# A change to a kernel

A Trainium2 kernel in Tile for eight cores. Each change is traced through the code before it is run; then its result is given, and at the end why.

## The inputs

From the reference program:

~~~python
D_MODEL = 2048
BATCH = 1
SEQ = 256
DEPTH = 1
D_FF = 5504
SSD_D_INNER = 2048
SSD_HEAD_DIM = 64
SSD_HEADS = SSD_D_INNER // SSD_HEAD_DIM
SSD_GROUPS = 4
SSD_HEADS_PER_GROUP = SSD_HEADS // SSD_GROUPS
SSD_STATE = 128
SSD_CONV = 4
SSD_CHUNK = 128
SSD_CONV_DIM = SSD_D_INNER + 2 * SSD_GROUPS * SSD_STATE
S5_WIDTH = 1024
S5_GROUP_SIZE = 16
S5_GROUPS = S5_WIDTH // S5_GROUP_SIZE
S5_STATE = 64
OFF_XBC = SSD_D_INNER
OFF_DT = OFF_XBC + SSD_CONV_DIM
OFF_U = OFF_DT + SSD_HEADS
OFF_GATES = OFF_U + S5_WIDTH
IN_COLS = OFF_GATES + 2 * D_MODEL
N_ADA = 9
EPS = 1e-6
kernel_name = "hybrid_ssd_s5_gated_macaron_block"
~~~

The reference program's inputs, by name, type and shape, before any split over the cores:

~~~text
x: bfloat16 [1, 256, 2048]
c: bfloat16 [1, 2048]
w_ada: bfloat16 [1, 2048, 18432]
b_ada: bfloat16 [1, 18432]
norm_ffn1: bfloat16 [1, 2048]
w_ffn1_in: bfloat16 [1, 2048, 11008]
w_ffn1_out: bfloat16 [1, 5504, 2048]
norm_mix: bfloat16 [1, 2048]
w_in: bfloat16 [1, 2048, 10272]
conv_w: bfloat16 [1, 4, 3072]
conv_b: bfloat16 [1, 3072]
dt_bias: bfloat16 [1, 32]
a_log: bfloat16 [1, 32]
d_ssd: bfloat16 [1, 32]
ssd_norm_w: bfloat16 [1, 2048]
w_a_proj: bfloat16 [1, 2048, 2048]
s5_lambda_re: bfloat16 [1, 64, 64]
s5_lambda_im: bfloat16 [1, 64, 64]
s5_b_re: bfloat16 [1, 64, 64, 16]
s5_b_im: bfloat16 [1, 64, 64, 16]
s5_c_re: bfloat16 [1, 64, 16, 64]
s5_c_im: bfloat16 [1, 64, 16, 64]
s5_d: bfloat16 [1, 64, 16]
s5_log_dt: bfloat16 [1, 64]
w_b_glu: bfloat16 [1, 1024, 4096]
w_out: bfloat16 [1, 2048, 2048]
norm_ffn2: bfloat16 [1, 2048]
w_ffn2_in: bfloat16 [1, 2048, 11008]
w_ffn2_out: bfloat16 [1, 5504, 2048]
norm_final: bfloat16 [2048]
~~~

## The kernel

This version passes the check below. Parts that the changes do not touch are left out, as marked.

~~~python
import math
from concourse import mybir
import concourse.bass as bass
import concourse.tile as tile
BF = mybir.dt.bfloat16
F32 = mybir.dt.float32
HF = mybir.dt.float16
I32 = mybir.dt.int32
AF = mybir.ActivationFunctionType
ALU = mybir.AluOpType
AX = ("core_a", "core_b", "hbm")
D = 2048
FF = 5504
FL = 688
FP = 704
EPS = 1e-6
OFF_XBC = 2048
OFF_DT = 5120
OFF_U = 5152
OFF_G = 6176
MAGIC = 12582912.0
TWO_PI = 6.2831850
HID_S = 1.0 / 64
SND_S = 1.0 / 16
XG_S = 1.0 / 16
DEPTH = 3
def input_shard_spec():
    return {
        "w_ffn1_out": (None, AX, None),
        "w_ffn2_out": (None, AX, None),
        "w_a_proj": (None, None, AX),
        "w_out": (None, None, AX),
        "norm_ffn1": (None, AX),
        "norm_mix": (None, AX),
        "norm_ffn2": (None, AX),
        "norm_final": (AX,),
        "ssd_norm_w": (None, AX),
        "dt_bias": (None, AX),
        "a_log": (None, AX),
        "d_ssd": (None, AX),
        "s5_lambda_re": (None, AX, None),
        "s5_lambda_im": (None, AX, None),
        "s5_b_re": (None, AX, None, None),
        "s5_b_im": (None, AX, None, None),
        "s5_c_re": (None, AX, None, None),
        "s5_c_im": (None, AX, None, None),
        "s5_d": (None, AX, None),
        "s5_log_dt": (None, AX),
    }
def kernel(tc, ins, outs):
    nc = tc.nc
    out = outs[0]
    V, S, G, T = nc.vector, nc.scalar, nc.gpsimd, nc.tensor
    pid = nc.partition_id()
    pid_g = pid // 2
    def spdma(o, i):
        return nc.sync.dma_start(out=o, in_=i)
    big = []
    gate = [None]
    def wdma(o, i, after=None):
        d = nc.sync.dma_start(out=o, in_=i)
        if len(big) >= DEPTH:
            tc.add_manual_dep(d.ins, big[-DEPTH].ins.name,
                              mybir.DependencyInfo(mybir.DependencyClass.Sync, mybir.DependencyReason.DATA),
                              reason="bounded queue")
        if gate[0] is not None:
            tc.add_manual_dep(d.ins, gate[0].ins.name,
                              mybir.DependencyInfo(mybir.DependencyClass.Sync, mybir.DependencyReason.DATA),
                              reason="leave the queues to an exchange")
            gate[0] = None
        big.append(d)
        return d
# ... lines 73 to 79 left out
    ):
        def tmp(shape, dt, name, tag="tmp", bufs=5):
            return act.tile(shape, dt, name=name, tag=tag, bufs=bufs)
        def small(shape, dt, name):
            return cst.tile(shape, dt, name=name)
        def acc(name, shape=(128, 512), dt=F32):
            return psp.tile(list(shape), dt, name=name, tag="acc", bufs=5)
        def msc(name, shape=(128, 512), dt=F32):
            return psp.tile(list(shape), dt, name=name, tag="msc", bufs=3)
        RS = rcv.tile([128, 8, 2, 256], HF, name="RS")
        R1 = rcv.tile([128, 8, 2, 258], HF, name="R1")
        R2 = rcv.tile([128, 8, 2, 258], HF, name="R2")
        mods1 = rcv.tile([128, 8, 4], F32, name="mods1")
        ssg = [rcv.tile([128, 8, 2], F32, name=f"ssg{i}") for i in range(4)]
# ... lines 94 to 99 left out
        with coll as cc:
            sem_i = [0]
            def bcast(o, i, acq=None, **pat):
                s = cc.sems[sem_i[0]]
                sem_i[0] += 1
                inc = cc.remote_dma_broadcast_einops(o, i, remote_sem=s, **pat)
                cc.wait_inc(s, 16, acquire=[o if acq is None else acq])
            ident = small([128, 128], BF, "ident")
            ones_bf = small([128, 128], BF, "ones_bf")
# ... lines 109 to 130 left out
            def load_ada(m):
                ts_ = []
                for q in range(2):
                    t = wts.tile([128, 8, 256], BF, name=f"ada{m}_{q}", tag="ada", bufs=4)
                    for e in range(2):
                        wdma(t[:, 4 * e:4 * e + 4, :],
                             wadav[:, 8 * q + 4 * e:8 * q + 4 * e + 4, bass.ds(pid * 256 + 2048 * m, 256)])
                    ts_.append(t)
                return ts_
            def load_ffn_in(w, nm, hook=None):
                return list(load_ffn_in_gen(w, nm, hook))
            def load_ffn_in_gen(w, nm, hook=None):
                wv = w[0].rearrange("(k p) c -> p k c", p=128)
                for q in range(4):
                    t = wts.tile([128, 4, 1440], BF, name=f"{nm}_{q}", tag="big", bufs=6)
                    for e in range(2):
                        for ab in range(2):
                            wdma(t[:, 2 * e:2 * e + 2, 752 * ab:752 * ab + FL],
                                 wv[:, 4 * q + 2 * e:4 * q + 2 * e + 2, bass.ds(pid * FL + FF * ab, FL)])
                            if hook:
                                hook()
                    yield t
            def pad_ffn_in(ts_):
                for t in ts_:
                    tc.keep_in_program_order(V.memset(t[:, :, FL:FP], 0.0))
                    tc.keep_in_program_order(V.tensor_copy(t[:, :, 704:752], t[:, :, 1392:1440]))
            def load_ffn_out(w, nm):
                t = wts.tile([128, 6, 2048], BF, name=nm, tag="outw", bufs=1)
                if nm == "wo1":
                    G.memset(t[:, 5, :], 0.0)
                wv = w[0, 0:640, :].rearrange("(k p) c -> p k c", p=128)
                for q in range(5):
                    for e in range(2):
                        wdma(t[:, q, 1024 * e:1024 * e + 1024], wv[:, q, 1024 * e:1024 * e + 1024])
                wdma(t[0:48, 5, :], w[0, 640:688, :])
                if nm == "wo2":
                    wdma(t[48:128, 5, :], w[0, 560:640, :])
                return t
# ... lines 169 to 175 left out
            pend = []
            def prow(key, n, src):
                rowsB[key] = cur[0]
                pend.append((prB[cur[0]:cur[0] + n, :], src))
                cur[0] += n
# ... lines 181 to 215 left out
            def hook():
                for _ in range(2):
                    nxt = next(pend_i, None)
                    if nxt is not None:
                        spdma(*nxt)
# ... lines 221 to 229 left out
            def ada_mod(m):
                ps = msc(f"psm{m}", (128, 2))
                for h in range(2):
                    for k in range(16):
                        mv = T.matmul(ps[:, h:h + 1], lhsT=wada[m][k // 8][:, k % 8, 128 * h:128 * h + 128],
                                 rhs=c_act[:, k:k + 1], start=(k == 0), stop=(k == 15))
                        if h == 0 and k == 0:
                            tc.keep_in_program_order(mv)
                for h in range(2):
                    V.tensor_tensor(out=modc[:, m, h:h + 1], in0=ps[:, h:h + 1],
                                    in1=colA[:, 16 + 9 * h + m:17 + 9 * h + m], op=ALU.add)
            def gain(name, norm_col, m):
                g = small([128, 2], F32, name)
                V.scalar_tensor_tensor(out=g[:], in0=modc[:, m, :], scalar=1.0, in1=norm_col,
                                       op0=ALU.add, op1=ALU.mult)
                return g
            def ffn1_in(h, w_in, hid):
                V.memset(hid[:, 5, :], 0.0)
                pss = [(acc if j < 5 else msc)(f"pf1_{j}", (128, 2, 256)) for j in range(6)]
                def group(j, q):
                    for ab in range(2 if j < 5 else 1):
                        c0 = 752 * ab + 128 * j
                        for k in range(4 * q, 4 * q + 4):
                            T.matmul(pss[j][:, ab, :], lhsT=w_in[q][:, k % 4, c0:c0 + 128], rhs=h[:, k, :],
                                     start=(k == 0 and ab == 0), stop=(k == 15), skip_group_check=True)
                for q in range(3):
                    for j in range(5):
                        group(j, q)
                    yield
                for j in range(6):
                    if j == 5:
                        pad_ffn_in(w_in)
                        for q in range(3):
                            group(j, q)
                    group(j, 3)
                    sa = tmp([128, 256], F32, f"sa1_{j}", tag="sa", bufs=3)
                    if j < 5:
                        S.activation(out=sa[:], in_=pss[j][:, 0, :], func=AF.Silu)
                        V.scalar_tensor_tensor(out=hid[:, j, :], in0=pss[j][:, 1, :], scalar=HID_S, in1=sa[:],
                                               op0=ALU.mult, op1=ALU.mult)
                    else:
                        S.activation(out=sa[64:112, :], in_=pss[j][0:48, 0, :], func=AF.Silu)
                        V.scalar_tensor_tensor(out=hid[0:48, j, :], in0=pss[j][64:112, 0, :], scalar=HID_S,
                                               in1=sa[64:112, :], op0=ALU.mult, op1=ALU.mult)
                yield
            ssx = small([128, 2], F32, "ssx")
            junk = [tmp([128, 2048], BF, f"junk{i}") for i in range(2)]
            S.activation(out=junk[0][:], in_=xt[0][:], func=AF.Square, accum_out=ssx[:, 0:1])
            V.scalar_tensor_tensor(out=junk[1][:], in0=xt[1][:], scalar=1.0, in1=xt[1][:],
                                   op0=ALU.mult, op1=ALU.mult, accum_out=ssx[:, 1:2])
            rsx = small([128, 2], F32, "rsx")
            V.tensor_scalar(out=rsx[:], in0=ssx[:], scalar1=1.0 / D, scalar2=EPS, op0=ALU.mult, op1=ALU.add)
            G.tensor_tensor(out=rsx[:], in0=rsx[:], in1=mhalf[:, 0:2], op=ALU.pow)
            xh = [tmp([128, 2048], HF, f"xh{i}") for i in range(2)]
            for i in range(2):
                V.tensor_scalar(out=xh[i][:], in0=xt[i][:], scalar1=rsx[:, i:i + 1], scalar2=None, op0=ALU.mult)
            xnT = [tmp([128, 8, 256], HF, f"xnT{i}") for i in range(2)]
            for q in range(4):
                ps = acc(f"psx{q}", (128, 4, 256), HF)
                for kk in range(4):
                    for i in range(2):
                        k = 4 * q + kk
                        T.transpose(ps[:, kk, 128 * i:128 * i + 128], xh[i][:, 128 * k:128 * k + 128], ident_h[:])
                dst = xnT[q // 2][:, 4 * (q % 2):4 * (q % 2) + 4, :]
                if q % 2 == 0:
                    S.copy(out=dst, in_=ps[:])
                else:
                    V.tensor_copy(dst, ps[:])
            ada_mod(1)
            ada_mod(0)
            mine1 = small([128, 4], F32, "mine1")
            V.scalar_tensor_tensor(out=mine1[:, 0:2], in0=modc[:, 1, :], scalar=1.0, in1=colA[:, 34:36],
                                   op0=ALU.add, op1=ALU.mult)
            V.tensor_copy(mine1[:, 2:4], modc[:, 0, :])
            bcast(mods1[:], mine1[:], repeat="R p f -> S p R f")
            h1 = act.tile([128, 16, 256], HF, name="h1", tag="h", bufs=1)
            for k in range(16):
                r, h = k // 2, k % 2
                if h == 0:
                    V.tensor_scalar(out=h1[:, k, :], in0=xnT[k // 8][:, k % 8, :], scalar1=mods1[:, r, h:h + 1],
                                    scalar2=mods1[:, r, 2 + h:3 + h], op0=ALU.mult, op1=ALU.add)
                else:
                    S.activation(out=h1[:, k, :], in_=xnT[k // 8][:, k % 8, :], func=AF.Identity,
                                 scale=mods1[:, r, h:h + 1], bias=mods1[:, r, 2 + h:3 + h])
            hid1 = act.tile([128, 6, 256], HF, name="hid1", tag="hid", bufs=1)
            f1 = ffn1_in(h1, wf1, hid1)
            next(f1)
            xres = act.tile([128, 2, 256], F32, name="xres", tag="xf", bufs=2)
            psr = acc("psr", (128, 2, 256), BF)
            for h in range(2):
                for i in range(2):
                    T.transpose(psr[:, h, 128 * i:128 * i + 128], xsl[:, i, 128 * h:128 * h + 128], ident[:])
            V.tensor_copy(xres[:], psr[:])
            psB = msc("psB", (128, 50), BF)
            T.transpose(psB[:, 0:nB], prB[0:nB, :], ident[0:nB, 0:nB])
            colB = small([128, 50], F32, "colB")
            V.tensor_copy(colB[:, 0:nB], psB[:, 0:nB])
            def cB(key, n=1):
                return colB[:, rowsB[key]:rowsB[key] + n]
            s5r = tmp([4, 3, 128], F32, "s5r")
# ... lines 330 to 348 left out
            def s4(name):
                return small([128, 4], F32, name)
            def tt(o, a, b, op):
                V.tensor_tensor(out=o, in0=a, in1=b, op=op)
            def ts(o, a, s1, s2, o0, o1):
                V.tensor_scalar(out=o, in0=a, scalar1=s1, scalar2=s2, op0=o0, op1=o1)
            def wrap(o, a, scratch):
                ts(scratch, a, MAGIC, -MAGIC, ALU.add, ALU.add)
                tt(o, a, scratch, ALU.subtract)
# ... lines 358 to 453 left out
            KORD = [2 * r + hf for hf in range(2) for r in range(8)]
            def ffn2_tools(R, w_in):
                pf = {}
                def part(j, ab, half):
                    if half == 0:
                        pf[j, ab] = acc(f"pf2_{j}{ab}", (128, 257))
                    c0 = 752 * ab + 128 * j
                    for r in range(8):
                        k = 2 * r + half
                        T.matmul(pf[j, ab][:], lhsT=w_in[k // 4][:, k % 4, c0:c0 + 128], rhs=R[:, r, half, 0:257],
                                 start=(half == 0 and r == 0), stop=(half == 1 and r == 7))
                return pf, part
            EARLY = [(0, 0), (0, 1), (1, 0), (1, 1), (2, 0)]
            def ffn2_in(pf, part, rs_fn, w_in):
                hid = act.tile([128, 6, 256], HF, name="hid2", tag="hid", bufs=1)
# ... lines 469 to 503 left out
                return hid
            def ffn_out(tag, hid, w_out, fill=None):
                for half in range(2):
                    snd = tmp([128, 8, 256], HF, f"snd{tag}{half}")
                    pos = [acc(f"po{tag}{half}{s2}", (128, 2, 256)) for s2 in range(4)]
                    def mm(s2, e, j):
                        c0 = 256 * (2 * s2 + e) + 128 * half
                        T.matmul(pos[s2][:, e, :], lhsT=w_out[:, j, c0:c0 + 128], rhs=hid[:, j, :],
                                 start=(j == 0 and e == 0), stop=(j == 5), skip_group_check=True)
# ... lines 513 to 529 left out
                def sum_half(half):
                    ps = msc(f"pr{tag}{half}", (128, 256))
                    for r in range(8):
                        T.matmul(ps[:], lhsT=ident_h[:], rhs=RS[:, r, half, :], start=(r == 0), stop=(r == 7))
                    return ps
                return sum_half
            hg = small([128, 2], F32, "hg1")
            def fill_a():
                ada_mod(2)
                V.tensor_scalar(out=hg[:], in0=modc[:, 2, :], scalar1=0.5 / SND_S, scalar2=None, op0=ALU.mult)
# ... lines 540 to 542 left out
            wi = [wts.tile([128, 4, 1440], BF, name=f"wi_{q}", tag="big", bufs=6) for q in range(4)]
            wiv = ins["w_in"][0].rearrange("(k p) c -> p k c", p=128)
            CU, CB, CC, CX, CDT, CZ, CGA, CGB = 0, 128, 256, 384, 640, 672, 928, 1184
# ... lines 546 to 555 left out
            def load_wi(lo, hi):
                for dst, src, n in segs[lo:hi]:
                    for q in range(4):
                        wdma(wi[q][:, :, dst:dst + n], wiv[:, 4 * q:4 * q + 4, bass.ds(src, n)])
# ... lines 560 to 566 left out
            def fill1(half):
                if half == 0:
                    ada_mod(3)
            sum1 = ffn_out("1", hid1, wo1, fill1)
            def ss_cols(tag, sq):
                ps = msc(f"pss{tag}", (128, 2))
                for t in range(2):
                    for half in range(2):
                        T.matmul(ps[:, t:t + 1], lhsT=sq[:, half, 128 * t:128 * t + 128], rhs=ones_bf[:, 0:1],
                                 start=(half == 0), stop=(half == 1))
                col = small([128, 2], F32, f"ssc{tag}")
                V.tensor_copy(col[:], ps[:])
                return col
            def resid(tag, sum_half, gcol, xprev, gnext, m=None, sg=None, R=None, between=None):
                xnew = act.tile([128, 2, 256], F32, name=f"x{tag}", tag="xf", bufs=2)
                xg = act.tile([128, 2, 258], HF, name=f"xg{tag}", tag="xg", bufs=3)
                sq = act.tile([128, 2, 256], BF, name=f"sq{tag}", tag="xg", bufs=3)
# ... lines 584 to 612 left out
                def rs_fn():
                    ps = msc(f"psn{tag}", (128, 256))
                    for t in range(2):
                        T.matmul(ps[:, 128 * t:128 * t + 128], lhsT=ones_f[:], rhs=dg[:, t, :], start=True, stop=True)
                    rst = act.tile([128, 256], F32, name=f"rst{tag}", tag="f1k", bufs=2)
                    V.tensor_copy(rst[:], ps[:])
                    return rst
                return xnew, rs_fn
            G2 = gain("G2", cB("nmix", 2), 4)
            V.tensor_scalar(out=G2[:], in0=G2[:], scalar1=XG_S, scalar2=None, op0=ALU.mult)
            PROJ = [CU, CB, CC, CDT, CX, CX + 128, CZ, CZ + 128, CGA, CGA + 128, CGB, CGB + 128]
            pj = {}
            def proj_part(c0, half):
                m = 4 if c0 == CDT else 128
                if half == 0:
                    pj[c0] = acc(f"pj{c0}", (128, 257))
                for r in range(8):
                    k = 2 * r + half
                    mm = T.matmul(pj[c0][0:m, :], lhsT=wi[k // 4][:, k % 4, c0:c0 + m], rhs=R1[:, r, half, 0:257],
                                  start=(half == 0 and r == 0), stop=(half == 1 and r == 7))
                    if c0 == CU and half == 1 and r == 0:
                        gate[0] = mm
            def proj_first():
                for c0 in PROJ[0:5]:
                    proj_part(c0, 0)
            x1, rs2 = resid("1", sum1, hg, xres, G2, 3, ssg[0], R1, proj_first)
            rst2 = []
# ... lines 640 to 644 left out
            mixw = wts.tile([128, 12288], BF, name="mixw", tag="outw", bufs=1)
# ... lines 646 to 657 left out
                    wdma(t[:, 4 * e:4 * e + 4, :], tv[:, 4 * e:4 * e + 4, :])
            for m in (5, 6):
                wada[m] = load_ada(m)
            def inproj(name, c0, m=128):
                if c0 not in pj:
                    proj_part(c0, 0)
                    proj_part(c0, 1)
                ps = pj[c0]
                t = tmp([128, 256], F32, "t" + name, tag="ta", bufs=2)
                bi = tmp([128, 2], F32, "bi" + name, tag="bi", bufs=3)
                V.tensor_copy(bi[0:m, 0:1], ps[0:m, 256:257])
                V.tensor_tensor(out=t[0:m, :], in0=ps[0:m, 0:256], in1=rst2[0][0:m, :], op=ALU.mult)
                return t, bi
            tu, bi = inproj("psu", CU)
            mixb = act.tile([128, 4096], BF, name="mixb", tag="h", bufs=1)
            uT = mixb[:, 2432:2688]
            S.activation(out=uT[:], in_=tu[:], func=AF.Identity, bias=bi[:, 0:1])
            bu = tmp([128, 2, 4, 256], BF, "bu")
            for q in range(2):
                for jj in range(2):
                    ps = msc(f"psbu{q}{jj}", (128, 2, 256))
                    for e in range(2):
                        T.matmul(ps[:, e, :], lhsT=bT[:, q, 2 * jj + e, :], rhs=uT[:], start=True, stop=True)
                    S.copy(out=bu[:, q, 2 * jj:2 * jj + 2, :], in_=ps[:])
            win = tmp([128, 2, 4, 256], BF, "win")
            wt = tmp([128, 2, 4, 256], BF, "wt")
            wsc, st, s2_ = bu, win, wt
            def scan(q, j):
                V.tensor_tensor_scan(out=wsc[:, q, j, :], data0=mg[:, j:j + 1].broadcast_to([128, 256]),
                                     data1=win[:, q, j, :], initial=0.0, op0=ALU.mult, op1=ALU.add)
            s5_steps = [
                lambda: tt(win[:, 0], bu[:, 0], cosT[:], ALU.mult),
                lambda: tt(wt[:, 0], bu[:, 1], sinT[:], ALU.mult),
                lambda: tt(win[:, 0], win[:, 0], wt[:, 0], ALU.add),
                lambda: tt(win[:, 1], bu[:, 1], cosT[:], ALU.mult),
                lambda: tt(wt[:, 1], bu[:, 0], sinT[:], ALU.mult),
                lambda: tt(win[:, 1], win[:, 1], wt[:, 1], ALU.subtract),
            ]
            s5_steps += [lambda q=q, j=j: scan(q, j) for q in range(2) for j in range(4)]
            s5_steps += [
                lambda: tt(st[:, 0], wsc[:, 0], cosT[:], ALU.mult),
                lambda: tt(s2_[:, 0], wsc[:, 1], sinT[:], ALU.mult),
                lambda: tt(st[:, 0], st[:, 0], s2_[:, 0], ALU.subtract),
                lambda: tt(st[:, 1], wsc[:, 0], sinT[:], ALU.mult),
                lambda: tt(s2_[:, 1], wsc[:, 1], cosT[:], ALU.mult),
                lambda: tt(st[:, 1], st[:, 1], s2_[:, 1], ALU.add),
            ]
            s5_it = iter(s5_steps)
            def s5_go(n):
                for _ in range(n):
                    f = next(s5_it, None)
                    if f is None:
                        return
                    f()
            xpad = tmp([128, 4, 259], BF, "xpad")
            V.memset(xpad[:, :, 0:3], 0.0)
            xc = mixb[:, 0:1024].rearrange("p (i f) -> p i f", i=4)
            def conv(i, dg, bias):
                ps = msc(f"pcv{i}", (128, 256))
                for t in range(4):
                    T.matmul(ps[:], lhsT=diag[:, 4 * dg + t, :], rhs=xpad[:, i, t:t + 256], start=(t == 0), stop=(t == 3))
                S.activation(out=xc[:, i, :], in_=ps[:], func=AF.Silu, bias=bias)
            for i, (c0, dg, key) in enumerate(((CB, 2, "cbB"), (CC, 3, "cbC"), (CX, 0, "cb0"), (CX + 128, 1, "cb1"))):
                t, bi = inproj(f"psx_{i}", c0)
                S.activation(out=xpad[:, i, 3:259], in_=t[:], func=AF.Identity, bias=bi[:, 0:1])
                conv(i, dg, cB(key))
                s5_go(3)
            td, bid = inproj("psd", CDT, 4)
            V.tensor_tensor(out=bid[0:4, 1:2], in0=bid[0:4, 0:1], in1=dtbf[:], op=ALU.add)
            BT, CT = xc[:, 0, :], xc[:, 1, :]
            dtv = small([4, 256], F32, "dtv")
            S.activation(out=dtv[:], in_=td[0:4, :], func=AF.Softplus, bias=bid[0:4, 1:2])
            dav = act.tile([4, 256], F32, name="dav", tag="f1k", bufs=2)
            V.tensor_scalar(out=dav[:], in0=dtv[:], scalar1=aneg[:], scalar2=None, op0=ALU.mult)
            csv = small([4, 256], F32, "csv")
            V.tensor_tensor_scan(out=csv[:], data0=ones_f[0:4, 0:1].broadcast_to([4, 256]), data1=dav[:], initial=0.0, op0=ALU.mult, op1=ALU.add)
            psT = msc("psT", (128, 4, 4))
            for c in range(2):
                T.transpose(psT[:, c, :], csv[:, 128 * c:128 * c + 128], ident_f[0:4, 0:4])
                T.transpose(psT[:, 2 + c, :], dtv[:, 128 * c:128 * c + 128], ident_f[0:4, 0:4])
            ctc = small([128, 4, 4], F32, "ctc")
            V.tensor_copy(ctc[:], psT[:])
            zs = mixb[:, 1024:1536].rearrange("p (i f) -> p i f", i=2)
            for i in range(2):
                t, bi = inproj(f"psz{i}", CZ + 128 * i)
                S.activation(out=zs[:, i, :], in_=t[:], func=AF.Silu, bias=bi[:, 0:1])
            s5_go(4)
            psCB = msc("psCB", (128, 384))
            T.matmul(psCB[:, 0:256], lhsT=BT[:, 0:128], rhs=CT[:, 0:256], start=True, stop=True)
            T.matmul(psCB[:, 256:384], lhsT=BT[:, 128:256], rhs=CT[:, 128:256], start=True, stop=True)
            cbm = mixb[:, 2048:2432]
            V.tensor_tensor(out=cbm[:], in0=psCB[:], in1=maskf[:], op=ALU.mult)
            psXT = msc("psXT", (128, 2, 256), BF)
            for c in range(2):
                for i in range(2):
                    T.transpose(psXT[:, c, 128 * i:128 * i + 128], xc[:, 2 + i, 128 * c:128 * c + 128], ident[:])
            xdt = mixb[:, 1536:2048].rearrange("p (c h d) -> p c h d", c=2, h=4)
            for c in range(2):
                V.tensor_tensor(out=xdt[:, c], in0=psXT[:, c, :].rearrange("p (h d) -> p h d", h=4),
                                in1=ctc[:, 2 + c, :].unsqueeze(2).broadcast_to([128, 4, 64]), op=ALU.mult)
            Mt = []
            for hp in range(2):
                psS = msc(f"psS{hp}", (128, 2, 256))
                E = tmp([128, 2, 384], F32, f"E{hp}")
                for e in range(2):
                    hh = 2 * hp + e
                    T.matmul(psS[:, e, :], lhsT=ident_f[0:4, hh:hh + 1].broadcast_to([4, 128]), rhs=csv[:], start=True, stop=True)
                    V.tensor_scalar(out=E[:, e, 0:256], in0=psS[:, e, :], scalar1=ctc[:, 0, hh:hh + 1], scalar2=0.0,
                                    op0=ALU.subtract, op1=ALU.min)
                    V.tensor_scalar(out=E[:, e, 256:384], in0=psS[:, e, 128:256], scalar1=ctc[:, 1, hh:hh + 1],
                                    scalar2=0.0, op0=ALU.subtract, op1=ALU.min)
                dec = tmp([128, 2, 384], BF, f"dec{hp}")
                S.activation(out=dec[:], in_=E[:], func=AF.Exp)
                V.tensor_tensor(out=dec[:], in0=dec[:], in1=cbm[:].unsqueeze(1).broadcast_to([128, 2, 384]), op=ALU.mult)
                Mt.append(dec)
            s5_go(2)
            yw = small([128, 2, 256], BF, "yw")
            ysq = act.tile([128, 2, 256], BF, name="ysq", tag="xg", bufs=3)
            yv = act.tile([128, 2, 256], F32, name="yv", tag="f2k", bufs=1)
            for i in range(2):
                psY = msc(f"psY{i}", (128, 256))
                for e in range(2):
                    hh = 2 * i + e
                    o = psY[64 * e:64 * e + 64, :]
                    T.matmul(o, lhsT=xdt[:, 0, hh, :], rhs=Mt[i][:, e, 0:256], start=True, stop=False)
                    T.matmul(o[:, 128:256], lhsT=xdt[:, 1, hh, :], rhs=Mt[i][:, e, 256:384], start=False, stop=True)
                V.scalar_tensor_tensor(out=yv[:, i, :], in0=xc[:, 2 + i, :], scalar=dcol[:, i:i + 1], in1=psY[:],
                                       op0=ALU.mult, op1=ALU.add)
                V.tensor_tensor(out=yv[:, i, :], in0=yv[:, i, :], in1=zs[:, i, :], op=ALU.mult)
                S.activation(out=yw[:, i, :], in_=yv[:, i, :], func=AF.Copy, scale=cB("ssdn", 2)[:, i:i + 1])
                V.tensor_tensor(out=ysq[:, i, :], in0=yv[:, i, :], in1=yv[:, i, :], op=ALU.mult)
                bcast(R2[:, :, i, 0:256].bitcast(BF), yw[:, i, :], repeat="R p f -> S p R f")
            colz = ss_cols("z", ysq)
            bcast(ssg[2][:], colz[:], repeat="R p f -> S p R f")
            s5_go(100)
            psyb = msc("psyb", (128, 256))
            for q in range(2):
                for j in range(4):
                    T.matmul(psyb[:], lhsT=cT[:, q, j, :], rhs=st[:, q, j, :], start=(q == 0 and j == 0),
                             stop=(q == 1 and j == 3))
            ybv = act.tile([128, 256], F32, name="ybv", tag="f1k", bufs=2)
            V.scalar_tensor_tensor(out=ybv[:], in0=uT[:], scalar=cB("s5d"), in1=psyb[:], op0=ALU.mult, op1=ALU.add)
            gb = small([128, 256], HF, "gb")
            S.activation(out=gb[:], in_=ybv[:], func=AF.Gelu_apprx_tanh)
            gbr = RS[:, :, 0, :]
            bcast(gbr, gb[:], repeat="R p f -> S p R f")
            gt = small([128, 2, 2, 256], BF, "gt")
            for ab, c0 in ((0, CGA), (1, CGB)):
                for i in range(2):
                    t, bi = inproj(f"psg{ab}{i}", c0 + 128 * i)
                    V.tensor_scalar(out=bi[:, 1:2], in0=bi[:, 0:1], scalar1=0.5, scalar2=None, op0=ALU.mult)
                    S.activation(out=gt[:, ab, i, :], in_=t[:], func=AF.Tanh, scale=0.5, bias=bi[:, 1:2])
            wf2 += list(wf2g)
            qb = small([128, 2, 256], BF, "qb")
            for i in range(2):
                ps = acc(f"pgl{i}", (128, 2, 256))
                for ab in range(2):
                    for k in range(8):
# ... lines 816 to 828 left out
            V.tensor_scalar(out=rgc[:], in0=rgc[:], scalar1=1.0 / 512, scalar2=EPS, op0=ALU.mult, op1=ALU.add)
            rgp = small([128, 8], F32, "rgp")
            G.tensor_tensor(out=rgp[:], in0=rgc[:].rearrange("p t g -> p (t g)"), in1=mhalf[:], op=ALU.pow)
            psGT = msc("psGT", (8, 128))
            tc.keep_in_program_order(T.transpose(psGT[:], rgp[:], ident_f[:]))
            rgr = small([8, 128], F32, "rgr")
            V.tensor_copy(rgr[:], psGT[:])
            rgb = tmp([128, 4, 256], BF, "rgb")
            for gp in range(2):
# ... lines 838 to 844 left out
            yn = act.tile([128, 16, 256], HF, name="yn", tag="h", bufs=1)
# ... lines 846 to 851 left out
            m1 = act.tile([128, 2, 256], F32, name="m1", tag="f2k", bufs=1)
# ... lines 853 to 860 left out
            def sum2(i):
                ps = msc(f"pwo{i}", (128, 256))
                for k in KORD:
                    T.matmul(ps[:], lhsT=wo[:, k, 128 * i:128 * i + 128], rhs=R1[:, k // 2, k % 2, 0:256],
                             start=(k == 0), stop=(k == 15))
                return ps
# ... lines 867 to 870 left out
            def ffn2_first():
                for j, ab in EARLY:
                    part(j, ab, 0)
# ... lines 874 to 906 left out
~~~

## The check

Each version is built for the chip and then run in the instruction-level simulator with its race detector on. The run must end, and the outputs must be finite and agree with the reference within bounds. A version can fail by a data race, a semaphore race, a deadlock, NaN or inf, wrong values, a read of memory that it has not written, or a refusal by the build. The simulator fills memory that was never written with NaN and refuses most reads of bytes that still belong to an earlier tile. Tile gives a tile its slot at its first write; tiles of one tag take their slots in the order in which the code first writes them, while other ready work may be reordered; a deadlock over slots is found when the kernel is built.

## Change 1, to the kernel above

~~~diff
--- before.py
+++ after.py
@@ -24,6 +24,14 @@
 SND_S = 1.0 / 16
 XG_S = 1.0 / 16
 DEPTH = 3
+class InOrder:
+    def __init__(self, tc, eng):
+        self.tc, self.eng = tc, eng
+    def __getattr__(self, name):
+        f = getattr(self.eng, name)
+        def call(*args, **kwargs):
+            return self.tc.keep_in_program_order(f(*args, **kwargs))
+        return call
 def input_shard_spec():
     return {
         "w_ffn1_out": (None, AX, None),
@@ -50,15 +58,16 @@
 def kernel(tc, ins, outs):
     nc = tc.nc
     out = outs[0]
-    V, S, G, T = nc.vector, nc.scalar, nc.gpsimd, nc.tensor
+    V, S, G, T = (InOrder(tc, e) for e in (nc.vector, nc.scalar, nc.gpsimd, nc.tensor))
+    Q = InOrder(tc, nc.sync)
     pid = nc.partition_id()
     pid_g = pid // 2
     def spdma(o, i):
-        return nc.sync.dma_start(out=o, in_=i)
+        return Q.dma_start(out=o, in_=i)
     big = []
     gate = [None]
     def wdma(o, i, after=None):
-        d = nc.sync.dma_start(out=o, in_=i)
+        d = Q.dma_start(out=o, in_=i)
         if len(big) >= DEPTH:
             tc.add_manual_dep(d.ins, big[-DEPTH].ins.name,
                               mybir.DependencyInfo(mybir.DependencyClass.Sync, mybir.DependencyReason.DATA),
@@ -152,8 +161,8 @@
                     yield t
             def pad_ffn_in(ts_):
                 for t in ts_:
-                    tc.keep_in_program_order(V.memset(t[:, :, FL:FP], 0.0))
-                    tc.keep_in_program_order(V.tensor_copy(t[:, :, 704:752], t[:, :, 1392:1440]))
+                    V.memset(t[:, :, FL:FP], 0.0)
+                    V.tensor_copy(t[:, :, 704:752], t[:, :, 1392:1440])
             def load_ffn_out(w, nm):
                 t = wts.tile([128, 6, 2048], BF, name=nm, tag="outw", bufs=1)
                 if nm == "wo1":
@@ -231,10 +240,8 @@
                 ps = msc(f"psm{m}", (128, 2))
                 for h in range(2):
                     for k in range(16):
-                        mv = T.matmul(ps[:, h:h + 1], lhsT=wada[m][k // 8][:, k % 8, 128 * h:128 * h + 128],
+                        T.matmul(ps[:, h:h + 1], lhsT=wada[m][k // 8][:, k % 8, 128 * h:128 * h + 128],
                                  rhs=c_act[:, k:k + 1], start=(k == 0), stop=(k == 15))
-                        if h == 0 and k == 0:
-                            tc.keep_in_program_order(mv)
                 for h in range(2):
                     V.tensor_tensor(out=modc[:, m, h:h + 1], in0=ps[:, h:h + 1],
                                     in1=colA[:, 16 + 9 * h + m:17 + 9 * h + m], op=ALU.add)
@@ -245,7 +252,7 @@
                 return g
             def ffn1_in(h, w_in, hid):
                 V.memset(hid[:, 5, :], 0.0)
-                pss = [(acc if j < 5 else msc)(f"pf1_{j}", (128, 2, 256)) for j in range(6)]
+                pss = [acc(f"pf1_{j}", (128, 2, 256)) for j in range(5)]
                 def group(j, q):
                     for ab in range(2 if j < 5 else 1):
                         c0 = 752 * ab + 128 * j
@@ -259,6 +266,7 @@
                 for j in range(6):
                     if j == 5:
                         pad_ffn_in(w_in)
+                        pss.append(msc("pf1_5", (128, 2, 256)))
                         for q in range(3):
                             group(j, q)
                     group(j, 3)
@@ -280,28 +288,33 @@
             rsx = small([128, 2], F32, "rsx")
             V.tensor_scalar(out=rsx[:], in0=ssx[:], scalar1=1.0 / D, scalar2=EPS, op0=ALU.mult, op1=ALU.add)
             G.tensor_tensor(out=rsx[:], in0=rsx[:], in1=mhalf[:, 0:2], op=ALU.pow)
-            xh = [tmp([128, 2048], HF, f"xh{i}") for i in range(2)]
+            dgx = tmp([128, 2, 128], HF, "dgx", tag="dg", bufs=1)
             for i in range(2):
-                V.tensor_scalar(out=xh[i][:], in0=xt[i][:], scalar1=rsx[:, i:i + 1], scalar2=None, op0=ALU.mult)
+                V.tensor_scalar(out=dgx[:, i, :], in0=ident_f[:], scalar1=rsx[:, i:i + 1], scalar2=None, op0=ALU.mult)
+            ada_mod(1)
             xnT = [tmp([128, 8, 256], HF, f"xnT{i}") for i in range(2)]
-            for q in range(4):
-                ps = acc(f"psx{q}", (128, 4, 256), HF)
-                for kk in range(4):
+            def x_part(q):
+                ps = acc(f"psx{q}", (128, 2, 256))
+                for kk in range(2):
                     for i in range(2):
-                        k = 4 * q + kk
-                        T.transpose(ps[:, kk, 128 * i:128 * i + 128], xh[i][:, 128 * k:128 * k + 128], ident_h[:])
-                dst = xnT[q // 2][:, 4 * (q % 2):4 * (q % 2) + 4, :]
+                        k = 2 * q + kk
+                        T.matmul(ps[:, kk, 128 * i:128 * i + 128], lhsT=xt[i][:, 128 * k:128 * k + 128],
+                                 rhs=dgx[:, i, :], start=True, stop=True)
+                dst = xnT[q // 4][:, 2 * (q % 4):2 * (q % 4) + 2, :]
                 if q % 2 == 0:
                     S.copy(out=dst, in_=ps[:])
                 else:
                     V.tensor_copy(dst, ps[:])
-            ada_mod(1)
+            for q in range(5):
+                x_part(q)
             ada_mod(0)
             mine1 = small([128, 4], F32, "mine1")
             V.scalar_tensor_tensor(out=mine1[:, 0:2], in0=modc[:, 1, :], scalar=1.0, in1=colA[:, 34:36],
                                    op0=ALU.add, op1=ALU.mult)
             V.tensor_copy(mine1[:, 2:4], modc[:, 0, :])
             bcast(mods1[:], mine1[:], repeat="R p f -> S p R f")
+            for q in range(5, 8):
+                x_part(q)
             h1 = act.tile([128, 16, 256], HF, name="h1", tag="h", bufs=1)
             for k in range(16):
                 r, h = k // 2, k % 2
@@ -315,7 +328,7 @@
             f1 = ffn1_in(h1, wf1, hid1)
             next(f1)
             xres = act.tile([128, 2, 256], F32, name="xres", tag="xf", bufs=2)
-            psr = acc("psr", (128, 2, 256), BF)
+            psr = msc("psr", (128, 2, 256), BF)
             for h in range(2):
                 for i in range(2):
                     T.transpose(psr[:, h, 128 * i:128 * i + 128], xsl[:, i, 128 * h:128 * h + 128], ident[:])
@@ -620,7 +633,7 @@
                 return xnew, rs_fn
             G2 = gain("G2", cB("nmix", 2), 4)
             V.tensor_scalar(out=G2[:], in0=G2[:], scalar1=XG_S, scalar2=None, op0=ALU.mult)
-            PROJ = [CU, CB, CC, CDT, CX, CX + 128, CZ, CZ + 128, CGA, CGA + 128, CGB, CGB + 128]
+            PROJ = [CDT, CU, CB, CC, CX, CX + 128, CZ, CZ + 128, CGA, CGA + 128, CGB, CGB + 128]
             pj = {}
             def proj_part(c0, half):
                 m = 4 if c0 == CDT else 128
@@ -630,7 +643,7 @@
                     k = 2 * r + half
                     mm = T.matmul(pj[c0][0:m, :], lhsT=wi[k // 4][:, k % 4, c0:c0 + m], rhs=R1[:, r, half, 0:257],
                                   start=(half == 0 and r == 0), stop=(half == 1 and r == 7))
-                    if c0 == CU and half == 1 and r == 0:
+                    if c0 == CDT and half == 1 and r == 0:
                         gate[0] = mm
             def proj_first():
                 for c0 in PROJ[0:5]:
@@ -658,107 +671,109 @@
                     wdma(t[:, 4 * e:4 * e + 4, :], tv[:, 4 * e:4 * e + 4, :])
             for m in (5, 6):
                 wada[m] = load_ada(m)
-            def inproj(name, c0, m=128):
-                if c0 not in pj:
-                    proj_part(c0, 0)
-                    proj_part(c0, 1)
+            def evac(c0, m=128):
                 ps = pj[c0]
-                t = tmp([128, 256], F32, "t" + name, tag="ta", bufs=2)
-                bi = tmp([128, 2], F32, "bi" + name, tag="bi", bufs=3)
+                t = tmp([128, 256], F32, f"t{c0}", tag="ta", bufs=2)
+                bi = tmp([128, 2], F32, f"bi{c0}", tag="bi", bufs=3)
                 V.tensor_copy(bi[0:m, 0:1], ps[0:m, 256:257])
                 V.tensor_tensor(out=t[0:m, :], in0=ps[0:m, 0:256], in1=rst2[0][0:m, :], op=ALU.mult)
                 return t, bi
-            tu, bi = inproj("psu", CU)
+            def proj(c0):
+                proj_part(c0, 0)
+                proj_part(c0, 1)
             mixb = act.tile([128, 4096], BF, name="mixb", tag="h", bufs=1)
+            xc = mixb[:, 0:1024].rearrange("p (i f) -> p i f", i=4)
+            zs = mixb[:, 1024:1536].rearrange("p (i f) -> p i f", i=2)
+            xdt = mixb[:, 1536:2048].rearrange("p (c h d) -> p c h d", c=2, h=4)
+            cbm = mixb[:, 2048:2432]
             uT = mixb[:, 2432:2688]
-            S.activation(out=uT[:], in_=tu[:], func=AF.Identity, bias=bi[:, 0:1])
+            xpad = tmp([128, 4, 259], BF, "xpad")
             bu = tmp([128, 2, 4, 256], BF, "bu")
-            for q in range(2):
-                for jj in range(2):
-                    ps = msc(f"psbu{q}{jj}", (128, 2, 256))
-                    for e in range(2):
-                        T.matmul(ps[:, e, :], lhsT=bT[:, q, 2 * jj + e, :], rhs=uT[:], start=True, stop=True)
-                    S.copy(out=bu[:, q, 2 * jj:2 * jj + 2, :], in_=ps[:])
             win = tmp([128, 2, 4, 256], BF, "win")
             wt = tmp([128, 2, 4, 256], BF, "wt")
             wsc, st, s2_ = bu, win, wt
+            BT, CT = xc[:, 0, :], xc[:, 1, :]
+            def ev_pad(i, c0):
+                t, bi = evac(c0)
+                S.activation(out=xpad[:, i, 3:259], in_=t[:], func=AF.Identity, bias=bi[:, 0:1])
+            def conv(i, dg, key):
+                ps = msc(f"pcv{i}", (128, 256))
+                for t in range(4):
+                    T.matmul(ps[:], lhsT=diag[:, 4 * dg + t, :], rhs=xpad[:, i, t:t + 256], start=(t == 0), stop=(t == 3))
+                S.activation(out=xc[:, i, :], in_=ps[:], func=AF.Silu, bias=cB(key))
+            def ev_z(i):
+                t, bi = evac(CZ + 128 * i)
+                S.activation(out=zs[:, i, :], in_=t[:], func=AF.Silu, bias=bi[:, 0:1])
+            gt = small([128, 2, 2, 256], BF, "gt")
+            def ev_gate(ab, i):
+                t, bi = evac((CGA, CGB)[ab] + 128 * i)
+                V.tensor_scalar(out=bi[:, 1:2], in0=bi[:, 0:1], scalar1=0.5, scalar2=None, op0=ALU.mult)
+                S.activation(out=gt[:, ab, i, :], in_=t[:], func=AF.Tanh, scale=0.5, bias=bi[:, 1:2])
+            def bu_part(q, jj):
+                ps = msc(f"psbu{q}{jj}", (128, 2, 256))
+                for e in range(2):
+                    T.matmul(ps[:, e, :], lhsT=bT[:, q, 2 * jj + e, :], rhs=uT[:], start=True, stop=True)
+                S.copy(out=bu[:, q, 2 * jj:2 * jj + 2, :], in_=ps[:])
             def scan(q, j):
                 V.tensor_tensor_scan(out=wsc[:, q, j, :], data0=mg[:, j:j + 1].broadcast_to([128, 256]),
                                      data1=win[:, q, j, :], initial=0.0, op0=ALU.mult, op1=ALU.add)
-            s5_steps = [
-                lambda: tt(win[:, 0], bu[:, 0], cosT[:], ALU.mult),
-                lambda: tt(wt[:, 0], bu[:, 1], sinT[:], ALU.mult),
-                lambda: tt(win[:, 0], win[:, 0], wt[:, 0], ALU.add),
-                lambda: tt(win[:, 1], bu[:, 1], cosT[:], ALU.mult),
-                lambda: tt(wt[:, 1], bu[:, 0], sinT[:], ALU.mult),
-                lambda: tt(win[:, 1], win[:, 1], wt[:, 1], ALU.subtract),
-            ]
-            s5_steps += [lambda q=q, j=j: scan(q, j) for q in range(2) for j in range(4)]
-            s5_steps += [
-                lambda: tt(st[:, 0], wsc[:, 0], cosT[:], ALU.mult),
-                lambda: tt(s2_[:, 0], wsc[:, 1], sinT[:], ALU.mult),
-                lambda: tt(st[:, 0], st[:, 0], s2_[:, 0], ALU.subtract),
-                lambda: tt(st[:, 1], wsc[:, 0], sinT[:], ALU.mult),
-                lambda: tt(s2_[:, 1], wsc[:, 1], cosT[:], ALU.mult),
-                lambda: tt(st[:, 1], st[:, 1], s2_[:, 1], ALU.add),
-            ]
-            s5_it = iter(s5_steps)
-            def s5_go(n):
-                for _ in range(n):
-                    f = next(s5_it, None)
-                    if f is None:
-                        return
-                    f()
-            xpad = tmp([128, 4, 259], BF, "xpad")
             V.memset(xpad[:, :, 0:3], 0.0)
-            xc = mixb[:, 0:1024].rearrange("p (i f) -> p i f", i=4)
-            def conv(i, dg, bias):
-                ps = msc(f"pcv{i}", (128, 256))
-                for t in range(4):
-                    T.matmul(ps[:], lhsT=diag[:, 4 * dg + t, :], rhs=xpad[:, i, t:t + 256], start=(t == 0), stop=(t == 3))
-                S.activation(out=xc[:, i, :], in_=ps[:], func=AF.Silu, bias=bias)
-            for i, (c0, dg, key) in enumerate(((CB, 2, "cbB"), (CC, 3, "cbC"), (CX, 0, "cb0"), (CX + 128, 1, "cb1"))):
-                t, bi = inproj(f"psx_{i}", c0)
-                S.activation(out=xpad[:, i, 3:259], in_=t[:], func=AF.Identity, bias=bi[:, 0:1])
-                conv(i, dg, cB(key))
-                s5_go(3)
-            td, bid = inproj("psd", CDT, 4)
+            td, bid = evac(CDT, 4)
             V.tensor_tensor(out=bid[0:4, 1:2], in0=bid[0:4, 0:1], in1=dtbf[:], op=ALU.add)
-            BT, CT = xc[:, 0, :], xc[:, 1, :]
             dtv = small([4, 256], F32, "dtv")
             S.activation(out=dtv[:], in_=td[0:4, :], func=AF.Softplus, bias=bid[0:4, 1:2])
+            tu, biu = evac(CU)
+            S.activation(out=uT[:], in_=tu[:], func=AF.Identity, bias=biu[:, 0:1])
+            proj(CX + 128)
+            ev_pad(0, CB)
+            for q in range(2):
+                for jj in range(2):
+                    bu_part(q, jj)
+            ev_pad(1, CC)
             dav = act.tile([4, 256], F32, name="dav", tag="f1k", bufs=2)
             V.tensor_scalar(out=dav[:], in0=dtv[:], scalar1=aneg[:], scalar2=None, op0=ALU.mult)
             csv = small([4, 256], F32, "csv")
-            V.tensor_tensor_scan(out=csv[:], data0=ones_f[0:4, 0:1].broadcast_to([4, 256]), data1=dav[:], initial=0.0, op0=ALU.mult, op1=ALU.add)
+            V.tensor_tensor_scan(out=csv[:], data0=ones_f[0:4, 0:1].broadcast_to([4, 256]), data1=dav[:], initial=0.0,
+                                 op0=ALU.mult, op1=ALU.add)
+            ev_pad(2, CX)
+            proj(CZ)
+            conv(0, 2, "cbB")
+            conv(1, 3, "cbC")
+            conv(2, 0, "cb0")
+            ev_pad(3, CX + 128)
+            tt(win[:, 0], bu[:, 0], cosT[:], ALU.mult)
+            G.tensor_tensor(out=wt[:, 1], in0=bu[:, 0], in1=sinT[:], op=ALU.mult)
+            tt(wt[:, 0], bu[:, 1], sinT[:], ALU.mult)
             psT = msc("psT", (128, 4, 4))
             for c in range(2):
                 T.transpose(psT[:, c, :], csv[:, 128 * c:128 * c + 128], ident_f[0:4, 0:4])
                 T.transpose(psT[:, 2 + c, :], dtv[:, 128 * c:128 * c + 128], ident_f[0:4, 0:4])
             ctc = small([128, 4, 4], F32, "ctc")
             V.tensor_copy(ctc[:], psT[:])
-            zs = mixb[:, 1024:1536].rearrange("p (i f) -> p i f", i=2)
-            for i in range(2):
-                t, bi = inproj(f"psz{i}", CZ + 128 * i)
-                S.activation(out=zs[:, i, :], in_=t[:], func=AF.Silu, bias=bi[:, 0:1])
-            s5_go(4)
+            proj(CZ + 128)
+            conv(3, 1, "cb1")
+            tt(win[:, 0], win[:, 0], wt[:, 0], ALU.add)
+            tt(win[:, 1], bu[:, 1], cosT[:], ALU.mult)
+            ev_z(0)
+            for j in range(2):
+                scan(0, j)
             psCB = msc("psCB", (128, 384))
             T.matmul(psCB[:, 0:256], lhsT=BT[:, 0:128], rhs=CT[:, 0:256], start=True, stop=True)
             T.matmul(psCB[:, 256:384], lhsT=BT[:, 128:256], rhs=CT[:, 128:256], start=True, stop=True)
-            cbm = mixb[:, 2048:2432]
             V.tensor_tensor(out=cbm[:], in0=psCB[:], in1=maskf[:], op=ALU.mult)
+            proj(CGA)
+            ev_z(1)
             psXT = msc("psXT", (128, 2, 256), BF)
             for c in range(2):
                 for i in range(2):
                     T.transpose(psXT[:, c, 128 * i:128 * i + 128], xc[:, 2 + i, 128 * c:128 * c + 128], ident[:])
-            xdt = mixb[:, 1536:2048].rearrange("p (c h d) -> p c h d", c=2, h=4)
             for c in range(2):
                 V.tensor_tensor(out=xdt[:, c], in0=psXT[:, c, :].rearrange("p (h d) -> p h d", h=4),
                                 in1=ctc[:, 2 + c, :].unsqueeze(2).broadcast_to([128, 4, 64]), op=ALU.mult)
-            Mt = []
-            for hp in range(2):
+            Ms = {}
+            def decay_part(hp):
                 psS = msc(f"psS{hp}", (128, 2, 256))
-                E = tmp([128, 2, 384], F32, f"E{hp}")
+                E = act.tile([128, 2, 384], F32, name=f"E{hp}", tag="hid", bufs=1)
                 for e in range(2):
                     hh = 2 * hp + e
                     T.matmul(psS[:, e, :], lhsT=ident_f[0:4, hh:hh + 1].broadcast_to([4, 128]), rhs=csv[:], start=True, stop=True)
@@ -766,30 +781,50 @@
                                     op0=ALU.subtract, op1=ALU.min)
                     V.tensor_scalar(out=E[:, e, 256:384], in0=psS[:, e, 128:256], scalar1=ctc[:, 1, hh:hh + 1],
                                     scalar2=0.0, op0=ALU.subtract, op1=ALU.min)
-                dec = tmp([128, 2, 384], BF, f"dec{hp}")
-                S.activation(out=dec[:], in_=E[:], func=AF.Exp)
-                V.tensor_tensor(out=dec[:], in0=dec[:], in1=cbm[:].unsqueeze(1).broadcast_to([128, 2, 384]), op=ALU.mult)
-                Mt.append(dec)
-            s5_go(2)
+                Ms[hp] = tmp([128, 2, 384], BF, f"dec{hp}")
+                S.activation(out=Ms[hp][:], in_=E[:], func=AF.Exp)
+            def decay_mul(hp):
+                V.tensor_tensor(out=Ms[hp][:], in0=Ms[hp][:], in1=cbm[:].unsqueeze(1).broadcast_to([128, 2, 384]), op=ALU.mult)
+            decay_part(0)
+            proj(CGA + 128)
+            tt(win[:, 1], win[:, 1], wt[:, 1], ALU.subtract)
+            decay_part(1)
+            for j in range(2, 4):
+                scan(0, j)
+            decay_mul(0)
             yw = small([128, 2, 256], BF, "yw")
             ysq = act.tile([128, 2, 256], BF, name="ysq", tag="xg", bufs=3)
             yv = act.tile([128, 2, 256], F32, name="yv", tag="f2k", bufs=1)
-            for i in range(2):
+            def y_part(i):
                 psY = msc(f"psY{i}", (128, 256))
                 for e in range(2):
                     hh = 2 * i + e
                     o = psY[64 * e:64 * e + 64, :]
-                    T.matmul(o, lhsT=xdt[:, 0, hh, :], rhs=Mt[i][:, e, 0:256], start=True, stop=False)
-                    T.matmul(o[:, 128:256], lhsT=xdt[:, 1, hh, :], rhs=Mt[i][:, e, 256:384], start=False, stop=True)
+                    T.matmul(o, lhsT=xdt[:, 0, hh, :], rhs=Ms[i][:, e, 0:256], start=True, stop=False)
+                    T.matmul(o[:, 128:256], lhsT=xdt[:, 1, hh, :], rhs=Ms[i][:, e, 256:384], start=False, stop=True)
                 V.scalar_tensor_tensor(out=yv[:, i, :], in0=xc[:, 2 + i, :], scalar=dcol[:, i:i + 1], in1=psY[:],
                                        op0=ALU.mult, op1=ALU.add)
                 V.tensor_tensor(out=yv[:, i, :], in0=yv[:, i, :], in1=zs[:, i, :], op=ALU.mult)
                 S.activation(out=yw[:, i, :], in_=yv[:, i, :], func=AF.Copy, scale=cB("ssdn", 2)[:, i:i + 1])
-                V.tensor_tensor(out=ysq[:, i, :], in0=yv[:, i, :], in1=yv[:, i, :], op=ALU.mult)
                 bcast(R2[:, :, i, 0:256].bitcast(BF), yw[:, i, :], repeat="R p f -> S p R f")
+                S.activation(out=ysq[:, i, :], in_=yv[:, i, :], func=AF.Square)
+            y_part(0)
+            ev_gate(0, 0)
+            decay_mul(1)
+            proj(CGB)
+            y_part(1)
+            for j in range(4):
+                scan(1, j)
+            ev_gate(0, 1)
             colz = ss_cols("z", ysq)
             bcast(ssg[2][:], colz[:], repeat="R p f -> S p R f")
-            s5_go(100)
+            proj(CGB + 128)
+            tt(st[:, 0], wsc[:, 0], cosT[:], ALU.mult)
+            tt(s2_[:, 0], wsc[:, 1], sinT[:], ALU.mult)
+            tt(st[:, 0], st[:, 0], s2_[:, 0], ALU.subtract)
+            tt(st[:, 1], wsc[:, 0], sinT[:], ALU.mult)
+            tt(s2_[:, 1], wsc[:, 1], cosT[:], ALU.mult)
+            tt(st[:, 1], st[:, 1], s2_[:, 1], ALU.add)
             psyb = msc("psyb", (128, 256))
             for q in range(2):
                 for j in range(4):
@@ -801,12 +836,8 @@
             S.activation(out=gb[:], in_=ybv[:], func=AF.Gelu_apprx_tanh)
             gbr = RS[:, :, 0, :]
             bcast(gbr, gb[:], repeat="R p f -> S p R f")
-            gt = small([128, 2, 2, 256], BF, "gt")
-            for ab, c0 in ((0, CGA), (1, CGB)):
-                for i in range(2):
-                    t, bi = inproj(f"psg{ab}{i}", c0 + 128 * i)
-                    V.tensor_scalar(out=bi[:, 1:2], in0=bi[:, 0:1], scalar1=0.5, scalar2=None, op0=ALU.mult)
-                    S.activation(out=gt[:, ab, i, :], in_=t[:], func=AF.Tanh, scale=0.5, bias=bi[:, 1:2])
+            ev_gate(1, 0)
+            ev_gate(1, 1)
             wf2 += list(wf2g)
             qb = small([128, 2, 256], BF, "qb")
             for i in range(2):
@@ -830,7 +861,7 @@
             rgp = small([128, 8], F32, "rgp")
             G.tensor_tensor(out=rgp[:], in0=rgc[:].rearrange("p t g -> p (t g)"), in1=mhalf[:], op=ALU.pow)
             psGT = msc("psGT", (8, 128))
-            tc.keep_in_program_order(T.transpose(psGT[:], rgp[:], ident_f[:]))
+            T.transpose(psGT[:], rgp[:], ident_f[:])
             rgr = small([8, 128], F32, "rgr")
             V.tensor_copy(rgr[:], psGT[:])
             rgb = tmp([128, 4, 256], BF, "rgb")
~~~

### Trace

1. The diff, hunk by hunk.
- `InOrder`: every call on V, S, G, T and the new `Q` goes through `tc.keep_in_program_order`; `spdma` and `wdma` use `Q`.
- `pad_ffn_in`, `ada_mod`, `psGT`: explicit wrappers dropped.
- `ffn1_in`: `pf1_5` is created at j == 5 (tag msc, 3 banks).
- x transposes: `xh` goes; `dgx` (tag dg, bufs 1) comes; eight `psx` tiles in acc (5 banks); three of them follow the `mods1` broadcast.
- `psr`: acc to msc.
- `PROJ`: CDT first; the gate moves to CDT.
- Projection and mixer: `inproj` becomes `evac` and `proj`; the S5 steps are laid out by hand; one product goes to G; `E` moves to tag hid; `ysq` moves to S; gates spread out.

2. `InOrder`. `d = Q.dma_start(...)` is later read as `big[-DEPTH].ins.name`, and `mm` as `gate[0].ins.name`. Both need `keep_in_program_order` to give back its instruction. The old code only discarded that result, so the printed lines leave this open; it is builder behaviour and no finding is made. The generator unpacks four engines into four names, in the right order.

3. What in-order issue changes. Each wrapped engine now follows code order, so a slot wait cannot be rescued by reordering. A cycle arises if a tile's first write needs a slot whose last user stands later in the code and needs that write or work behind it on the same engine. Each tag is therefore counted below.

4. x path. `T.matmul(ps[:, kk, 128*i:...], lhsT=xt[i][:, 128*k:...], rhs=dgx[:, i, :])` gives sum over p of xt[p, 128k+m] · rs[p] · (p == n), the scaled transpose. For q = 0, k is 0, 1 into `xnT[0][:, 0:2]`; q = 4 gives k = 8, 9 into `xnT[1][:, 0:2]`; q = 7 gives k = 14, 15 into `xnT[1][:, 6:8]`. All 16 planes are written before h1 reads them.
PSUM: 2·256·4 = 2048 bytes, one bank. Four matmuls each carry start=True, which clears bits but not data, and none accumulates, so finished quarters survive.
Types: `xsl` is transposed by a BF ident into a BF tile and DMAs on sync cannot cast, which points to a bf16 x; the load of `xt` is left out. Bf16 stationary with fp16 moving already occurs in `group`. The fp16 rounding of rsx is no larger in kind than that of the former `xh`.

5. acc at the start. psx0 to psx4 fill five banks; psx5 needs psx0, whose S.copy is earlier in code. pf1_0 to pf1_4 then hold all five from `next(f1)` until j reaches each group(j, 3). The old `psr` would have been a sixth acc tile before that; with T in order it would block, and `psr = msc(...)` takes it out. Whether left-out lines before the end of f1 use acc cannot be told.

6. `pf1_5`. `pss` has five entries when q = 0..2 run with j in 0..4; the append precedes `group(5, 0)`, so `pss[5]` exists. For j == 5, columns 640 to 768 are read: 688 to 704 zeroed, 704 to 752 copied, both by `pad_ffn_in` just before, so every column is written. Rows 112 to 127 of the result are unused.

7. acc in the projections. `proj_first` opens CDT, CU, CB, CC, CX: five banks. The old first five are the same set, so the left-out second halves cover the same tiles either way they are written. Then `evac(CDT)` and `evac(CU)` come before `proj(CX + 128)`: live 4. CB, CC, CX evacuated: 1. CZ makes 2, CX+128 leaves 1, and so on: never over 2 afterwards. The last two, CGB and CGB+128, are read by `ev_gate(1, 0)` and `(1, 1)`. Every key evacuated has been projected.

8. The gate. The next `wdma` waits for CDT's half-1 matmul at r = 0. It needs R1, whose send is in `resid`, and wi, whose loads are issued earlier on Q, so no loop appears among the printed lines.

9. Tag f1k, two slots. Is there a cycle here? rst1 is still read by `ev_gate(1, 0)`, which V runs after the write to `ybv`. rst1 and `dav` hold the two slots; `ybv` is third. With a fixed rotation `ybv` would wait for rst1 and V would block itself. Slots, however, come from the free pool, and `dav` is released by the `csv` scan, long before. `ybv` takes that slot.

10. Tag tmp, five slots. First writes run xpad, bu, win, wt, dec0, dec1. Five fit; dec1 needs one back. xpad's last reader is `conv(3, 1, "cb1")`, before `decay_part(0)`, so dec1 has it. The former E0 and E1 no longer compete. Tiles of the earlier phase in left-out lines cannot be counted.

11. Tag hid, one slot. hid1 is 6·256·2 = 3072 bytes; E is 2·384·4 = 3072. E0 follows hid1's readers in ffn_out. E1's V writes wait for S's Exp of E0, which `decay_part(0)` issued already. hid2 follows Exp of E1. No growth, no cycle.

12. Tags msc, ta, bi. psbu11 needs psbu00's copy, earlier on S. psT needs pcv0's Silu, earlier. psS1, psY0, psY1 each have earlier readers. ta (2): the tile for CB reuses td, last read by Softplus, earlier in code. bi (3): bid is last read there too.

13. S5 values. Does an in-place scan destroy an input? `wsc` is `bu`. `scan(0, 0)` overwrites bu[:, 0, 0], which G's `wt[:, 1] = bu[:, 0]·sinT` and V's win[:, 0] must read first. Both stand earlier, and the G-to-V order is a WAR dependence that Tile tracks. bu[:, 1] is last read by `tt(win[:, 1], ...)`, before `scan(1, j)`. The subtraction precedes `scan(1, j)`. All eight scans precede the first write to `st`, which is `win`. The G operands are the tiles V read, including `cosT`'s twin `sinT`; none of the printed ones is PSUM, which the Trainium skill closes to GpSimd.

14. Mixer values. CB, CC, CX, CX+128 go to xc 0 to 3 with dg 2, 3, 0, 1 as before. The xpad border is memset before any conv. cbm is written before `decay_mul(0)`; xdt needs ctc and xc 2, 3, all written. `Ms[hp]` is written by Exp, then multiplied, then read by `y_part(hp)`; zs 0 and 1 precede `y_part`. `ysq` by S Square equals the former product and precedes `ss_cols`.

15. Exchanges. Broadcast order stays mods1, ..., yw0, yw1, colz, gb, so `sem_i` gives the same semaphore to the same exchange. gb lands in peers' RS; it depends on uT, hence on R1 from all peers, each of which formed its xg after `sum_half` read RS. R1's send is in partly left-out `resid`; its place is unchanged.

16. Weighing. No printed fault was found. The riskiest new access is the `ybv` write before the last reads of rst1 on an in-order V, closed by the `csv` scan releasing `dav`. Next is dec1, closed by `conv(3, 1, "cb1")`. What remains is a slot deadlock through a left-out user of acc, tmp or Q, now that reordering is gone. The forecast is a pass, with a deadlock as the main residual risk.

Verdict before the run: it passes the check (chance of passing: 71 in 100).

### Result

The version passed the check.

## Why change 1 passed

A near version deadlocked:

~~~text
concourse.bass_interp.DeadlockException: Deadlock detected!
Tile psr_421 (needed by I-422, InstMatmult from kernel.py::33) is waiting for a slot of tag 'acc' of pool 'ps' (bufs=5); all of that tag's slots are held by pf1_0_374, pf1_1_375, pf1_2_376, pf1_3_377, pf1_4_378.
If the tiles on a line above must be live at the same time, raise bufs= for their tag or give some of them another tag.
Core 0, ins I-423, InstMatmult from kernel.py::33 deadlocked waiting for instruction I-422, InstMatmult from kernel.py::33 to start in instruction I-423
Core 0, ins I-424, InstMatmult from kernel.py::33 deadlocked waiting for instruction I-422, InstMatmult from kernel.py::33 to start in instruction I-424
[cut]
~~~

From that version to this one:

~~~diff
--- before.py
+++ after.py
@@ -253,5 +253,5 @@
             def ffn1_in(h, w_in, hid):
                 V.memset(hid[:, 5, :], 0.0)
-                pss = [(acc if j < 5 else msc)(f"pf1_{j}", (128, 2, 256)) for j in range(6)]
+                pss = [acc(f"pf1_{j}", (128, 2, 256)) for j in range(5)]
                 def group(j, q):
                     for ab in range(2 if j < 5 else 1):
@@ -267,4 +267,5 @@
                     if j == 5:
                         pad_ffn_in(w_in)
+                        pss.append(msc("pf1_5", (128, 2, 256)))
                         for q in range(3):
                             group(j, q)
@@ -328,5 +329,5 @@
             next(f1)
             xres = act.tile([128, 2, 256], F32, name="xres", tag="xf", bufs=2)
-            psr = acc("psr", (128, 2, 256), BF)
+            psr = msc("psr", (128, 2, 256), BF)
             for h in range(2):
                 for i in range(2):
~~~

`InOrder` makes every `T` instruction keep code order. `next(f1)` runs `group(j, 0)` for j 0 to 4, so pf1_0 to pf1_4 take all five "acc" slots. Each slot is freed only after `group(j, 3)`, in the later stages of `f1`, and after the reads that follow it. The `psr` transposes stand between.

In the near version `psr = acc(...)` made `psr` a sixth "acc" tile. The message names exactly this: psr_421, needed by I-422, waits for 'acc' (bufs=5), held by pf1_0_374 to pf1_4_378. I-423 and I-424 wait for I-422 to start. The matmuls that would free a slot stand behind it on the same in-order engine.

`psr = msc(...)` breaks the cycle. Its "msc" slot is freed by `V.tensor_copy(xres[:], psr[:])`, which needs nothing from the later stages of `ffn1_in`.

The other two hunks only move the `pf1_5` call. A tile gets its slot at its first write, which is `group(5, 0)` in both versions, so they very likely do not matter (not run separately).

The kernel before the change also had `psr = acc(...)`. There only marked instructions kept program order, so the later `group` matmuls could pass the waiting transposes.

The deciding rule, slots at first write plus in-order issue, comes from the stated check, the code and the message.

On a chip. No chip run of this version is shown, and a pass in the simulator leaves that open.

The trace in hindsight. The forecast was right. Step 5 decided it: it counts five "acc" banks held from `next(f1)` and says the old `psr` "would have been a sixth acc tile", which would block with `T` in order. The near version's message says the same. Step 3 says that each tag is counted below, but "xf", "xg", "h", "f2k", "sa" and "dg" are not counted. 

Step 16 ranks the `ybv` write and dec1 as riskiest, although step 5 had the tightest place. Step 12 counts "msc" without psr, psB and pf1_5; the first two are freed by V copies that stand before `f1` resumes.

The pass settles, for the build, step 2's doubt about what `keep_in_program_order` returns, and the slot doubts of steps 5, 10 and 16. Step 4's type of x and step 15's sends rest partly on left-out lines. Step 9's free-pool reading fits the pass.

To carry over. When a change puts an engine in program order, count each tag's slots along the code. A tile first written while all its tag's slots are held must not wait for a release that needs a later instruction of the same engine.
